# A change to a kernel

A Trainium2 kernel in raw Bass. Each change is traced through the code before it is run; then its result is given, and at the end why.

## The inputs

From the reference program:

~~~python
D_MODEL = 1024
BATCH = 1
SEQ = 512
DEPTH = 2
DEC_BATCH = 8
DEC_SEQ = 1
PAST_LEN = 1024
PAGE_SIZE = 128
N_MIXERS = 2
N_GLA_LAYERS = (DEPTH + 1) // 2
N_NSA_LAYERS = DEPTH // 2
D_FF = 4 * D_MODEL
EPS = 1e-6
GLA_HEADS = 4
GLA_DK_TOT = D_MODEL // 2
GLA_DV_TOT = D_MODEL
GLA_DK = GLA_DK_TOT // GLA_HEADS
GLA_DV = GLA_DV_TOT // GLA_HEADS
GLA_GATE_RANK = 16
GLA_TAU = 16.0
GLA_CHUNK = 64
GLA_IN = 2 * GLA_DK_TOT + 2 * GLA_DV_TOT + GLA_GATE_RANK
NSA_HEADS = 16
NSA_KV_HEADS = 4
NSA_GROUP = NSA_HEADS // NSA_KV_HEADS
HEAD_DIM = D_MODEL // NSA_HEADS
NSA_QD = NSA_HEADS * HEAD_DIM
NSA_KVD = NSA_KV_HEADS * HEAD_DIM
NSA_IN = NSA_QD + 6 * NSA_KVD + 3 * NSA_HEADS
L_CMP = 32
CMP_STRIDE = 16
CMP_HIDDEN = 4 * HEAD_DIM
L_SLC = 64
SLC_RATIO = L_SLC // CMP_STRIDE
N_SEL = 16
WINDOW = 512
NSA_QBLOCK = 64
ROT_DIM = HEAD_DIM // 4
ROPE_THETA = 500000.0
kernel_name = 'gla_nsa_hybrid_step'
~~~

The reference program's inputs, by name, type and shape:

~~~text
x_prompt: float32 [1, 512, 1024]
x_sample: float32 [8, 1, 1024]
state_gla: float32 [1, 8, 4, 128, 256]
cache_k_cmp: float32 [1, 80, 128, 4, 64]
cache_v_cmp: float32 [1, 80, 128, 4, 64]
cache_k_slc: float32 [1, 80, 128, 4, 64]
cache_v_slc: float32 [1, 80, 128, 4, 64]
cache_k_win: float32 [1, 8, 512, 4, 64]
cache_v_win: float32 [1, 8, 512, 4, 64]
page_table: int32 [8, 8]
norm_mix: float32 [2, 1024]
norm_mlp: float32 [2, 1024]
mlp_up: float32 [2, 1024, 4096]
mlp_down: float32 [2, 4096, 1024]
gla_w_in: float32 [1, 1024, 3088]
gla_w_gate2: float32 [1, 16, 512]
gla_b_gate: float32 [1, 512]
gla_g_out: float32 [1, 256]
gla_w_out: float32 [1, 1024, 1024]
nsa_w_in: float32 [1, 1024, 2608]
nsa_b_gate: float32 [1, 48]
nsa_g_q: float32 [1, 64]
nsa_g_k: float32 [1, 3, 64]
nsa_g_kcmp: float32 [1, 64]
nsa_cmp_pe: float32 [1, 2, 32, 64]
nsa_cmp_w1: float32 [1, 2, 32, 64, 256]
nsa_cmp_b1: float32 [1, 2, 256]
nsa_cmp_w2: float32 [1, 2, 256, 64]
nsa_w_out: float32 [1, 1024, 1024]
~~~

## The kernel

This version passes the check below. Parts that the changes do not touch are left out, as marked.

~~~python
import numpy as np
import concourse.bass as bass
from concourse import mybir
from contextlib import ExitStack
F32 = mybir.dt.float32
F32R = mybir.dt.float32r
BF16 = mybir.dt.bfloat16
I32 = mybir.dt.int32
ALU = mybir.AluOpType
ACT = mybir.ActivationFunctionType
AX = mybir.AxisListType
D = 1024
NP = 512
NS = 8
T = NP + NS
# ... lines 16 to 19 left out
TT = NP // 128
# ... lines 21 to 27 left out
HD = 64
KV, GQ = 4, 4
PAST = 1024
PAGE = 128
WIN = 512
CS = 16
NB = PAST // CS - 1
# ... lines 35 to 45 left out
KV_FIRST, KV_LAST = (0, 1, 2, 3, 4, 5, 8, 9), (6, 7, 10, 11)
KOFF = [TT * SUB * (s * (s + 1) // 2) for s in range(NSUB + 1)]
# ... lines 48 to 52 left out
    at = 0
# ... lines 54 to 62 left out
    at = 0
# ... lines 64 to 69 left out
def trunk(nc, ins, outs):
    ctx = ExitStack()
    with ctx:
# ... lines 73 to 79 left out
        phase = blocks[-1][0]
        mem_base = nc.sbuf_base - 4 * TOTAL
        at = {}
# ... lines 83 to 95 left out
        ring = carve("ring", 2 * 4096).rearrange("p (s c n) -> p s c n", s=2, c=8)
# ... lines 97 to 110 left out
        def part(name, start, *shape):
            return nc.alloc_sbuf_tensor_at(name, [128, *shape], F32R, offset=mem_base + 4 * start)
# ... lines 113 to 172 left out
        nq = carve("nq", DC * T).rearrange("p (c t) -> p c t", t=T)
        nk = carve("nk", 4 * T).rearrange("p (c t) -> p c t", t=T)
# ... lines 175 to 177 left out
        kc = carve("kc", 2 * 9 * (NB + 2)).rearrange("p (c b n) -> p c b n", c=2, b=9)
# ... lines 179 to 199 left out
        w1 = cols("ring", 4096, 4096).rearrange("p (j n) -> p j n", j=16)
        w1_part = [part("w1_high", at["no"][0], 16, 256), part("w1_rest", at["ring"][0], 16, 256)]
        ws_part = [part("ws_high", at["xT"][0], 8, 256), part("ws_rest", at["xT"][0] + 2048, 8, 256)]
        xt_raw = [cols("lq", 768 * b, 768) for b in range(2)]
        ws_raw = [cols("lq", 1536 + 256 * b, 256) for b in range(2)]
        xt_high = [part(f"xt_high{b}", at["kvt"][0] + 1536 * 2 * b, 768) for b in range(3)]
        xt_rest = [part(f"xt_rest{b}", start, 768)
# ... lines 207 to 212 left out
        assert at["nq"][0] == phase and 6 * T % 8 == 0 and at["kc"][1] >= 1024 + 8
        pw_part = [[part("pw_high0", wk + 10 * T, DC, 128), part("pw_rest0", wk + 10 * T + 1024, DC, 128)],
                   [part("pw_high1", phase + 6 * T, DC, 128), part("pw_rest1", -(-at["kc"][0] // 8) * 8, DC, 128)]]
        pw_late = [part("pw_late_high", at["xT"][0] + 2048, DC, 128), pw_part[1][1]]
# ... lines 217 to 221 left out
        pct = W(5376, 2 * 256).rearrange("p (s e q) -> p s e q", s=2, e=2)
        small = W(6640, 64)
        ptt = [kvt[:, 0:TT, start:start + 256].rearrange("p k (a q) -> p k a q", a=2) for start in (0, 256, 512, 1024)]
# ... lines 225 to 232 stand in the diff
        kt4 = [[W(2048, 1024), W(3072, 1024)], [W(6400, 1024), columns_of(at["rstd"][0], 1024)]]
        lq4 = lq[:, 0:512].rearrange("p (x b r) -> p x b r", x=2, b=NS)
        fold = W(7432, 32)
# ... lines 236 to 238 left out
        scm = W(5888, NB)
# ... lines 240 to 247 left out
        prob = cols("nq", 0, (CS + RT) * 128).rearrange("p (s g o x h) -> p s g o x h", g=4, o=2, x=2, h=8)
        prob_cmp = cols("nq", (CS + RT) * 128, 256).rearrange("p (y g o x h) -> p y g o x h", y=2, g=4, o=2, x=2, h=8)
        prob_new = cols("nq", (CS + RT + 2) * 128, 256).rearrange("p (x n) -> p x n", x=2)
        o_rows = W(2048, 1024)
        assert 3072 + DC * T <= 7504
        no_part = [part("no_high", wk + 3072, DC, T), part("no_rest", at["no"][0], DC, T)]
        no_high_w = [part(f"no_w_high{j}", at[name][0] + offset, DC, 128)
# ... lines 255 to 266 left out
        x_in = [sem(f"x_in{half}") for half in range(2)]
# ... lines 268 to 323 left out
        roped = sem("roped")
# ... lines 325 to 333 left out
        pe_sum_ready = sem("pe_sum_ready")
        w1_high_ready, w1_sum_rest_ready = sem("w1_high_ready"), sem("w1_sum_rest_ready")
        rows_in = [sem(f"rows_in{p}") for p in range(2)]
        st_copied = sem("st_copied")
        xt_odd_high_ready, xt_dif_rest_ready = sem("xt_odd_high_ready"), sem("xt_dif_rest_ready")
# ... lines 339 to 343 left out
        vc_ready = sem("vc_ready")
        vcz_lq_zero = sem("vcz_lq_zero")
        lq_ready = sem("lq_ready")
# ... lines 347 to 351 left out
        ks_zero_ready, ks_high_ready, qk_ready = sem("ks_zero_ready"), sem("ks_high_ready"), sem("qk_ready")
# ... lines 353 to 379 left out
        def product(name, s):
            assert name not in turn
            turn[name] = (s, count[s])
            count[s] += 1
# ... lines 384 to 409 left out
        for what, n in GLA_STEPS:
# ... lines 411 to 418 left out
        chunks = [("kv", j) for j in KV_FIRST] + [("q", c) for c in range(DC)] + [("kv", j) for j in KV_LAST]
        kv_turned = {j: n + 1 for n, j in enumerate(KV_FIRST + KV_LAST)}
        is_roped = [kind == "q" or j in ROPED for kind, j in chunks]
        turned = [sum(is_roped[:n]) for n in range(len(chunks) + 1)]
# ... lines 423 to 434 left out
        product(("ms", 2), 2)
        for what, n in steps():
            product((what, n), {"z": n % 2, "nm": 2, "sw": 3, "tok": 3, "gt": 0, "gates": 1}[what])
# ... lines 438 to 467 left out
        copied, split_from, split_into, hid_count = {}, {}, {}, {}
        n_act = n_dve = n_hid = 0
        for what, r, sp in compression_steps():
# ... lines 471 to 476 left out
            elif what == "xs":
                n_act += 1
                n_dve += 1
                split_into[r, sp] = (n_act, n_dve)
# ... lines 481 to 489 left out
        for what, r, sp in compression_steps():
            if what == "pb":
                product(("pb", r), 2)
            elif what == "x":
                product(("xt2", r, sp), 2 + sp % 2)
# ... lines 495 to 501 stand in the diff
            yield "prep", 0
            yield "rest", 0
            yield "cs", 0
            yield "cw", 0
            for u in range(UNITS + LAG + 1):
# ... lines 507 to 515 left out
                if u % 8 == 5 and j < GROUPS:
                    yield "cw", j
                    yield "rest", j
# ... lines 519 to 526 left out
        for what, n in attention_steps():
            if what in ("cs", "ct", "s", "t", "ao"):
                product((what, n), {"cs": CMP_BANK, "ct": CMP_BANK, "s": n % 2, "t": 2, "ao": OUT_BANK}[what])
# ... lines 530 to 536 left out
        product("d_slc", 0)
        product("d_win", 1)
        for m in range(24):
            if m == 10:
                product("imp", 2)
            product(("d_kt", m), 2 + m % 2)
        for m in range(4):
            product(("d_pt", m), 2 + (m + 1) % 2)
        product("d_o", 0)
        product("d_ot", 1)
        for n in range(DC):
            product(("nout", n), 2 + n % 2)
        mlp_products(1)
        for c in range(DC):
            product(("yt", c), c % 4)
# ... lines 552 to 597 left out
        def _(sp):
# ... lines 599 to 602 left out
            for half in range(2):
                n = slice(512 * half, 512 * half + 512)
                sp.dma_start(xin[:, :, n], ins["x_prompt"][:, :, n].rearrange("o (t p) n -> p (o t) n", p=128))\
                    .then_inc(x_in[half], 16)
# ... lines 607 to 658 left out
            for kv in range(2):
                if kv == 0:
                    sp.wait_ge(tile_used[1], (TILE_NSA_OUT - 1) // 2)
                else:
                    sp.wait_ge(w1_sum_rest_ready, 24)
                    sp.wait_ge(pe_sum_ready, 1)
# ... lines 665 to 696 left out
        def _(pool):
# ... lines 698 to 706 left out
            def decay_keys(h):
                pool.wait_ge(dif_exp, h + 1)
                pool.wait_ge(gz_ready, 2 * GH)
                for s in range(NSUB):
                    w = SUB * (s + 1)
                    part = kp2[:, h % 2, KOFF[s]:KOFF[s + 1]].rearrange("p (c j) -> p c j", c=TT)
# ... lines 713 to 715 left out
            def gla_weights_rest(n):
# ... lines 717 to 719 left out
                nc.gpsimd.tensor_tensor(gw_rest2[:, t % 2, :, columns], ring[:, t % 2, :, columns], high.bitcast(F32),
                                        ALU.subtract).then_inc(gw_rest_ready, 1)
# ... lines 722 to 731 left out
            def out_weights_rest(n):
                s, columns = (TILE_GLA_OUT + n // 4) % 2, slice(128 * (n % 4), 128 * (n % 4) + 128)
                pool.wait_ge(ow_high_ready, n + 1)
                nc.gpsimd.tensor_tensor(gw_rest2[:, s, :, columns], ring[:, s, :, columns],
                                        go_high_w[n % 4][:, :, :].bitcast(F32), ALU.subtract).then_inc(ow_rest_ready, 1)
# ... lines 737 to 769 left out
            def projection_rest(n):
                pool.wait_ge(pw_high_ready, n + 1)
                if n == len(chunks):
                    nc.gpsimd.tensor_tensor(pw_part[0][1][:, :, 0:48], wgate, pw_part[0][0][:, :, 0:48].bitcast(F32),
                                            ALU.subtract).then_inc(pw_rest_ready, 1)
                    return
                t = TILE_NSA_IN + n // 4
                high, rest = projection_parts(n)
                nc.gpsimd.tensor_tensor(rest[:, :, :], ring[:, t % 2, :, 128 * (n % 4):128 * (n % 4) + 128],
                                        high[:, :, :].bitcast(F32), ALU.subtract).then_inc(pw_rest_ready, 1)
# ... lines 780 to 785 left out
            for c in range(DC // 2):
                pool.wait_ge(mixed_high_ready, DC + c + 1)
                nc.gpsimd.tensor_tensor(u_part[1][:, c, :], hT[:, c, :], u_part[0][:, c, :].bitcast(F32),
                                        ALU.subtract).then_inc(mixed_rest_ready[0], 1)
# ... lines 790 to 802 left out
            for r in range(10):
# ... lines 804 to 806 left out
                for sp in range(8):
# ... lines 808 to 810 left out
                    if (r, sp) == (0, 2):
                        pool.wait_ge(roped, turned[len(chunks)])
# ... lines 813 to 833 left out
            for what, n in attention_steps():
                if what == "prep":
                    for e in range(2):
                        last = nc.gpsimd.memset(ks_rest[e][:, n // 4, :, 128 * (n % 4):128 * (n % 4) + 128].bitcast(F32), 0.0)
                    last.then_inc(ks_zero_ready, 1)
# ... lines 839 to 855 left out
            pool.wait_ge(lq_ready, 2)
            nc.gpsimd.memset(cols("nq", 0, (CS + RT + 2) * 128), 0.0).then_inc(prob_zero, 1)
# ... lines 858 to 860 left out
            for n in range(DC):
                s, columns = (TILE_NSA_OUT + n // 4) % 2, slice(128 * (n % 4), 128 * (n % 4) + 128)
                pool.wait_ge(ow_high_ready, DC + n + 1)
                nc.gpsimd.tensor_tensor(gw_rest2[:, s, :, columns], ring[:, s, :, columns],
                                        no_high_w[n % 4][:, :, :].bitcast(F32), ALU.subtract).then_inc(ow_rest_ready, 1)
# ... lines 866 to 875 left out
        def _(act):
# ... lines 877 to 904 left out
            for c in range(DC):
# ... lines 906 to 910 left out
                if c == 4:
                    act.wait_ge(gla_small_in, 48)
                    nc.scalar.activation(wgr_part[0][:, :, :], wgr, ACT.Copy).then_inc(wgr_high_ready, 1)
# ... lines 914 to 944 left out
            for n in range(20):
# ... lines 946 to 968 left out
                elif n == 19:
                    nc.scalar.activation(gvd_part[0:NS, :], gvd, ACT.Copy).then_inc(gv_ready, 1)
# ... lines 971 to 975 left out
            def out_weights_high(n):
                nc.scalar.activation(go_high_w[n % 4][:, :, :], ring[:, (TILE_GLA_OUT + n // 4) % 2, :,
                                                                    128 * (n % 4):128 * (n % 4) + 128],
                                     ACT.Copy).then_inc(ow_high_ready, 1)
# ... lines 980 to 989 left out
            for what, h in GLA_STEPS:
                if what == "kt":
# ... lines 992 to 994 left out
                    nc.scalar.activation(kdt2[:, h % 2, :, :], ps[:, 0, :].rearrange("p (c k) -> p c k", c=TT),
                                         ACT.Copy).then_inc(kt_ready, 1)
# ... lines 997 to 1002 left out
                elif what == "o":
                    ps, fr = await_product(act, ("o", h))
                    nc.scalar.activation(go[:, 2 * h:2 * h + 2, 0:NP], ps[:, :, :], ACT.Copy).then_inc(go_ready, 1)
                    act.wait_ge(go_ready, h + 1 + (h == GH - 1))
                    act.sem_inc(fr, 1)
                elif what == "dd":
                    act.wait_ge(od_full, 2)
                    nc.scalar.activation(od_rows, slot[3][:, 1, 0:DV], ACT.Copy).then_inc(ogd_ready, 1)
# ... lines 1011 to 1022 left out
                elif what == "sq":
                    nc.scalar.activation(osq, go[:, 2 * h:2 * h + 2, 0:NP], ACT.Square).then_inc(osq_ready, 1)
                    if h == GH - 1:
                        out_high(2)
                        act.wait_ge(ogd_ready, 2)
                        nc.scalar.activation(go_part[0][:, :, NP:T], go[:, :, NP:T], ACT.Copy).then_inc(heads_high_ready, 1)
# ... lines 1029 to 1056 left out
            def projection_high(n):
                if n == len(chunks):
                    act.wait_ge(nsa_small_in, 48)
                    nc.scalar.activation(pw_part[0][0][:, :, 0:48], wgate, ACT.Copy).then_inc(pw_high_ready, 1)
# ... lines 1061 to 1066 left out
                nc.scalar.activation(projection_parts(n)[0][:, :, :], ring[:, t % 2, :, 128 * (n % 4):128 * (n % 4) + 128],
                                     ACT.Copy).then_inc(pw_high_ready, 1)
            def nsa_out_weights_high(n):
                nc.scalar.activation(no_high_w[n % 4][:, :, :], ring[:, (TILE_NSA_OUT + n // 4) % 2, :,
                                                                    128 * (n % 4):128 * (n % 4) + 128],
                                     ACT.Copy).then_inc(ow_high_ready, 1)
            def feed_forward(layer, x_before):
                base = TILE_FF1 if layer else TILE_FF0
                def weights_high(i, k):
# ... lines 1076 to 1078 left out
                    nc.scalar.activation(w_part[k % 4][0][:, :, :], ring[:, s, :, 128 * (k % 4):128 * (k % 4) + 128],
                                         ACT.Copy).then_inc(w_high_ready, 1)
# ... lines 1081 to 1085 left out
                for c in range(DC):
# ... lines 1087 to 1096 left out
                    nc.scalar.activation(h_part[0][:, c, :], gx2[:, c % 2, :], ACT.Copy).then_inc(h_high_ready, 1)
# ... lines 1098 to 1100 left out
                def panel(i, last):
                    for n in range(BLOCKS):
# ... lines 1103 to 1114 left out
                        if n < DC:
                            act.wait_ge(usq_ready, done)
                            nc.scalar.activation(u_part[0][:, n, :], usq2[:, n % 2, :], ACT.Copy)\
# ... lines 1118 to 1125 left out
            for c in range(DC):
                act.wait_ge(h_ready, DC + c + 1)
                nc.scalar.activation(u_part[0][:, c, :], hT[:, c, :], ACT.Copy).then_inc(mixed_high_ready, 1)
# ... lines 1129 to 1137 left out
            for n, (kind, j) in enumerate(chunks):
                ps, fr = await_product(act, ("z", n))
                if n >= 4 and turned[n - 3]:
                    act.wait_ge(roped, turned[n - 3])
                if is_roped[n]:
                    nc.scalar.activation(halves(sq4[:, n % 4, :]), tok(ps), ACT.Square)
                nc.scalar.activation(halves(z4[:, n % 4, :]), tok(ps), ACT.Copy).then_inc(z_ready, 1)
                act.wait_ge(z_ready, n + 1)
                act.sem_inc(fr, 1)
                if n + 2 <= len(chunks):
# ... lines 1148 to 1152 left out
            act.wait_ge(roped, turned[len(chunks) - 3])
            nc.scalar.activation(halves(z4[0:48, 0, :]), tok(ps)[0:48, :, :], ACT.Copy).then_inc(z_ready, 1)
            act.wait_ge(z_ready, len(chunks) + 1)
            act.sem_inc(fr, 1)
# ... lines 1157 to 1162 stand in the diff
                if what == "x":
                    if g == 0:
                        if sp == 0:
# ... lines 1166 to 1170 left out
                        nc.scalar.activation(w1_part[0][:, sp::8, :], w1[:, sp::8, :], ACT.Copy).then_inc(w1_high_ready, 1)
                    ps, fr = await_product(act, ("xt2", r, sp))
                    if 8 * r + sp >= 2:
                        i = 8 * r + sp - 2
                        act.wait_ge(xt_dif_rest_ready, split_into[i // 8, i % 8][1])
                    odd = ps[:, 0, 1:512:2] if g < 4 else ps[:, 0, 0:128]
                    nc.scalar.activation(xt_raw[sp % 2][:, 0:256 if g < 4 else 128], odd, ACT.Copy)\
                        .then_inc(xt_odd_high_ready, 1)
                    if g == 0:
                        act.wait_ge(w1_sum_rest_ready, 24 * kv + 3 * sp + 1)
                        nc.scalar.activation(ws_part[0][:, sp, :], ws_raw[sp % 2], ACT.Copy).then_inc(w1_high_ready, 1)
                elif what == "xs":
                    i = 8 * r + sp
                    if g < 4:
                        act.wait_ge(xt_dif_rest_ready, split_from[r, sp])
                    else:
                        act.wait_ge(xt_odd_high_ready, copied[r, sp])
                    act.sem_inc(free[where(("xt2", r, sp))[0]], 1)
                    if i >= 3:
# ... lines 1190 to 1195 stand in the diff
                        act.wait_ge(full[3], where(("c", r - 1))[1] + 1)
                    middle = middle_bank(r).rearrange("p (c j) -> p c j", c=2)
                    nc.scalar.activation(hid.rearrange("p c m n -> p c (m n)").rearrange("p c (j x) -> p c j x", x=2),
                                         middle.unsqueeze(3).to_broadcast([128, 2, 256, 2]), ACT.Copy).then_inc(hid_ready, 1)
# ... lines 1200 to 1215 left out
                elif what == "c" and kv == 0:
# ... lines 1217 to 1220 left out
                    nc.scalar.activation(kcx[:, 0:w], ps[:, 0, 0:w], ACT.Copy)
# ... lines 1222 to 1231 left out
            def exps_behind():
                held = None
                for step in attention_steps():
# ... lines 1235 to 1238 left out
                    else:
                        yield step
                        if step[0] == "t" and held:
                            yield held
# ... lines 1243 to 1259 stand in the diff
                elif what == "s":
                    t = unit(n)[1]
                    w = 128 * (t + 1)
# ... lines 1263 to 1274 left out
                elif what == "t":
# ... lines 1276 to 1282 left out
                    nc.scalar.activation(ptt[n % 4][:, 0:t + 1, :, :].rearrange("p k a q -> p a k q"),
                                         ps[:, :, 0:128 * (t + 1)].rearrange("p a (k q) -> p a k q", q=128),
                                         ACT.Copy).then_inc(pt_ready, 1)
                    act.wait_ge(pt_ready, n + 1)
                    act.sem_inc(fr, 1)
                elif what == "ct":
# ... lines 1289 to 1291 left out
                    nc.scalar.activation(pct[:, n % 2, :, :], ps[:, 0, 0:256].rearrange("p (e q) -> p e q", e=2),
                                         ACT.Copy).then_inc(pct_ready, 1)
# ... lines 1294 to 1300 left out
            for m in range(24):
# ... lines 1302 to 1306 left out
                nc.scalar.activation(kt4[m // 2 % 2][m % 2], ps.rearrange("p a n -> p (a n)"), ACT.Copy).then_inc(kt_ready, 1)
                act.wait_ge(kt_ready, GH + m + 1)
                act.sem_inc(fr, 1)
                if m == 2:
                    exp_rows(0, 0, scm, NB)
# ... lines 1312 to 1331 left out
            for c in range(DC):
                nc.scalar.activation(no_part[0][:, c, 0:NP], no[:, c, 0:NP], ACT.Copy).then_inc(heads_high_ready, 1)
# ... lines 1334 to 1339 left out
            nc.scalar.activation(no_part[0][:, :, NP:T], no[:, :, NP:T], ACT.Copy).then_inc(heads_high_ready, 1)
            feed_forward(1, X_FF0)
        @block.vector
        def _(dve):
# ... lines 1344 to 1422 left out
            def decay_exponents(h):
# ... lines 1424 to 1435 left out
                for s in range(NSUB):
                    w = SUB * (s + 1)
                    ref = SUB * s + SUB // 2 - 1
                    part = kp2[:, h % 2, KOFF[s]:KOFF[s + 1]].rearrange("p (c j) -> p c j", c=TT)
# ... lines 1440 to 1489 left out
            for what, n in GLA_STEPS:
# ... lines 1491 to 1526 left out
                elif what == "sq" and n == GH - 1:
                    dve.wait_ge(heads_high_ready, 3)
                    nc.vector.tensor_tensor(go_part[1][:, 4:6, 0:NP], go[:, 4:6, 0:NP], go_part[0][:, 4:6, 0:NP].bitcast(F32),
                                            ALU.subtract).then_inc(go_rest_ready["heads"], 1)
                    dve.wait_ge(heads_high_ready, 4)
                    nc.vector.tensor_tensor(go_part[1][:, :, NP:T], go[:, :, NP:T], go_part[0][:, :, NP:T].bitcast(F32),
                                            ALU.subtract).then_inc(go_rest_ready["decode"], 1)
# ... lines 1534 to 1538 left out
            def add_to_x(name, before, layer):
                for c in range(DC):
# ... lines 1541 to 1550 left out
                    nc.vector.tensor_tensor(h_part[1][:, c, :], gx2[:, c % 2, :], h_part[0][:, c, :].bitcast(F32),
                                            ALU.subtract).then_inc(h_rest_ready, 1)
# ... lines 1553 to 1555 left out
            def weights_rest(layer, i, k):
# ... lines 1557 to 1560 left out
                nc.vector.tensor_tensor(w_part[k % 4][1][:, :, :], ring[:, s, :, 128 * (k % 4):128 * (k % 4) + 128],
                                        w_part[k % 4][0][:, :, :].bitcast(F32), ALU.subtract).then_inc(w_rest_ready, 1)
# ... lines 1563 to 1565 left out
            def feed_forward(layer, before):
# ... lines 1567 to 1570 left out
                def panel(i, last):
                    for n in range(BLOCKS):
# ... lines 1573 to 1587 left out
                        if n < DC:
                            dve.wait_ge(u_high_ready, done)
                            nc.vector.tensor_tensor(u_part[1][:, n, :], u, u_part[0][:, n, :].bitcast(F32),
                                                    ALU.subtract).then_inc(u_rest_ready, 1)
# ... lines 1592 to 1599 left out
            for c in range(DC // 2, DC):
                dve.wait_ge(mixed_high_ready, DC + c + 1)
                nc.vector.tensor_tensor(u_part[1][:, c, :], hT[:, c, :], u_part[0][:, c, :].bitcast(F32),
                                        ALU.subtract).then_inc(mixed_rest_ready[1], 1)
# ... lines 1604 to 1609 left out
            def add_rotated(n):
                kind, j = chunks[n]
                dve.wait_ge(cos_ready, turned[n] + 1)
                if kind == "q":
                    dst = nq[:, j, :]
                elif j < 4:
                    dst = z4[:, n % 4, :]
                else:
                    dst = nk[:, {4: 0, 5: 1, 8: 2, 9: 3}[j], :]
                nc.vector.tensor_tensor(dst, sq4[:, n % 4, :], z4[:, n % 4, :], ALU.add).then_inc(roped, 1)
            k = 0
            for what, n in steps():
                kind, j = chunks[n]
# ... lines 1623 to 1630 left out
                elif what == "sw":
# ... lines 1632 to 1634 left out
                    if n + 1 == len(chunks) or not is_roped[n + 1]:
# ... lines 1636 to 1646 left out
            dve.sem_inc(fr, 1)
            dve.sem_inc(gate_biased, 1)
            dve.wait_ge(bf_ready, 3)
            for x in xt_raw:
# ... lines 1651 to 1656 stand in the diff
                if what == "pb":
                    ps, fr = await_product(dve, ("pb", r))
                    nc.vector.tensor_tensor(hid_bias[:, 2 * r:2 * r + 2], ps[:, 0, 0:2],
                                            P("cmp_b1")[:, 2 * r:2 * r + 2], ALU.add).then_inc(bias_ready, 1)
                    dve.wait_ge(bias_ready, r + 1)
                    dve.sem_inc(fr, 1)
                elif what == "x":
                    if g == 0:
                        dve.wait_ge(w1_in, 16 * (kv + 2))
                        nc.vector.tensor_tensor(ws_raw[sp % 2], w1[:, sp, :], w1[:, sp + 8, :], ALU.add)\
                            .then_inc(w1_sum_rest_ready, 1)
                    if r in (1, 4) and (r, sp) != (1, 7):
# ... lines 1669 to 1679 left out
                        if sp == (6 if r == 1 else 7):
                            dve.sem_inc(pe_sum_ready, 1)
                    if g < 4:
# ... lines 1683 to 1685 left out
                        nc.vector.tensor_tensor(xt_raw[sp % 2][:, 256:512], ps[:, 0, 0:512:2], odd, ALU.subtract)
                        nc.vector.tensor_tensor(xt_raw[sp % 2][:, 512:767], ps[:, 0, 2:512:2], odd[:, 0:255], ALU.subtract)\
                            .then_inc(xt_dif_rest_ready, 1)
                    if g == 0:
                        dve.wait_ge(w1_high_ready, 16 * kv + 2 * sp + 1)
                        nc.vector.tensor_tensor(w1_part[1][:, sp::8, :], w1[:, sp::8, :],
                                                w1_part[0][:, sp::8, :].bitcast(F32), ALU.subtract).then_inc(w1_sum_rest_ready, 1)
                        dve.wait_ge(w1_high_ready, 16 * kv + 2 * sp + 2)
                        nc.vector.tensor_tensor(ws_part[1][:, sp, :], ws_raw[sp % 2],
                                                ws_part[0][:, sp, :].bitcast(F32), ALU.subtract).then_inc(w1_sum_rest_ready, 1)
                elif what == "xs":
                    i, w = 8 * r + sp, tokens_of(r)[1]
# ... lines 1698 to 1703 stand in the diff
                    ends = slot[where(("hid", r))[0]].rearrange("p c (x j) -> p c j x", x=2)
                    nc.vector.tensor_tensor(sums, ends, sums, ALU.add).then_inc(hid_ready, 1)
                elif what == "ht":
                    hidden = slot[where(("hid", r))[0]]
                    dve.wait_ge(full_mm, 8 * r + 8)
# ... lines 1709 to 1714 stand in the diff
                    for p in range(2):
                        v = lambda a: a[:, w // 2 * p:w // 2 * (p + 1)].rearrange("p (b n) -> p b n", n=nb)
                        if g < 4:
                            last = nc.vector.scalar_tensor_tensor(kc[:, p, 2 * g:2 * g + 2, 0:nb], v(kcx), P("g_kc"), v(kcr),
                                                                  ALU.mult, ALU.mult)
                            continue
                        for e in range(2):
                            r = slice(64 * e, 64 * e + 64)
# ... lines 1723 to 1725 left out
                elif what == "c" and kv == 1:
# ... lines 1727 to 1731 left out
                        for q in range(GQ):
                            ins_ = nc.vector.tensor_copy(vcz[32 * q:32 * q + NBP, :, q, :],
                                                         ps[0:NBP, 0, 0:256].rearrange("p (h d) -> p h d", h=KV))
# ... lines 1735 to 1772 stand in the diff
                    sc = ps[:, 0, 0:2 * GQ * CW].rearrange("p (e g n) -> p e g n", e=2, g=GQ)
                    spread = lambda a: a.unsqueeze(3).to_broadcast([128, 2, GQ, CW])
                    link(nc.vector.tensor_reduce(cw[0], sc, AX.X, ALU.max))
                    link(nc.vector.tensor_scalar(cw[0], cw[0], -1e20, None, ALU.max))
                    if n:
                        dve.wait_ge(full[CMP_BANK], where(("ct", n - 1))[1] + 1)
                    nc.vector.tensor_tensor(pcs, sc, spread(cw[0]), ALU.subtract).then_inc(c_diff, 1)
# ... lines 1780 to 1808 left out
            for p in range(2):
                grid = lq[:, 256 * p:256 * p + 288].rearrange("q (g x) -> q g x", x=72)[:, :, 0:64]\
                    .rearrange("q g (o r) -> q g o r", o=2)
                for e in range(2):
                    last = nc.vector.tensor_copy(grid[64 * e:64 * e + 64, :, :, 4 * e:4 * e + 4],
                                                 nq[64 * e:64 * e + 64, 4 * p:4 * p + 4, NP:T].rearrange(
                                                     "q h (g o) -> q g o h", o=2))
            last.then_inc(lq_ready, 1)
# ... lines 1817 to 1880 left out
            for c in range(DC):
                dve.wait_ge(heads_high_ready, GH + 2 + c + 1)
                nc.vector.tensor_tensor(no_part[1][:, c, 0:NP], no[:, c, 0:NP], no_part[0][:, c, 0:NP].bitcast(F32),
                                        ALU.subtract).then_inc(no_rest_ready, 1)
# ... lines 1885 to 1900 left out
            nc.vector.tensor_tensor(no_part[1][:, :, NP:T], no[:, :, NP:T], no_part[0][:, :, NP:T].bitcast(F32),
                                    ALU.subtract).then_inc(no_rest_ready, 1)
# ... lines 1903 to 1913 left out
        def _(pe):
            mm = nc.tensor.matmul
            ident = C("ident")
            def dense(ps, weights, moving, chunks, wait=None):
# ... lines 1918 to 1977 left out
            for n in range(20):
# ... lines 1979 to 1983 left out
                for k in range(DC):
                    high, rest = gw_high2[:, q % 2, k, :], gw_rest2[:, q // 2, k, 256 * (q % 2):256 * (q % 2) + 256]
# ... lines 1986 to 2105 left out
            for what, n in steps():
# ... lines 2107 to 2118 left out
                elif what == "sw":
                    pe.wait_ge(normed, turned[n] + 1)
                    ps, fu = claim(pe, ("sw", n))
                    dense(ps, lambda k: C("swap"), lambda k: z4[:, n % 4, :], 1).then_inc(fu, 1)
                elif what == "gt":
                    pe.wait_ge(pw_rest_ready, len(chunks) + 1)
                    ps, fu = claim(pe, ("gt", 0))
                    split_products(ps, [w[:, :, 0:48] for w in pw_part[0]], u_part).then_inc(fu, 1)
                elif what == "gates":
                    pe.wait_ge(z_ready, len(chunks) + 1)
# ... lines 2129 to 2134 left out
                else:
                    if is_roped[n]:
                        pe.wait_ge(roped, turned[n] + 1)
# ... lines 2138 to 2143 left out
            for what, r, sp in compression_steps():
# ... lines 2145 to 2148 left out
                if what == "pb":
                    pe.wait_ge(pe_sum_ready, r + 1)
# ... lines 2151 to 2162 left out
                elif what in ("ma", "mb"):
                    b = (8 * r + sp) % 3
                    terms = ((0, 0), (0, 1), (1, 0))
                    if what == "ma":
                        if sp == 0:
                            psh, fuh = claim(pe, ("hid", r))
                        pe.wait_ge(xt_dif_rest_ready, split_into[r, sp][1])
                        if g == 0:
                            pe.wait_ge(w1_sum_rest_ready, 24 * kv + 3 * sp + 3)
                    if g == 4:
                        half = int(what == "mb")
                        for wp, xp in terms:
                            last = mm(psh[:, 0, 0:256], xt_part[xp][b][:, half:half + 128],
                                      w1_part[wp][:, 8 * half + sp, :], start=sp == 0 and half == 0 and wp == xp,
                                      stop=sp == 7 and half == 1 and wp == 1)
                    elif what == "ma":
                        for c in range(2):
                            for half in range(2):
                                for wp, xp in terms:
                                    last = mm(psh[:, c, 256 * half:256 * half + 256],
                                              w1_part[wp][:, 8 * half + sp, 128 * c:128 * c + 128],
                                              xt_part[xp][b][:, 256 + 256 * half:512 + 256 * half],
                                              start=sp == 0 and half == 0 and wp == xp, stop=sp == 7 and wp == 1,
# ... lines 2186 to 2220 left out
                    last.then_inc(fu, 1)
                elif what == "cn":
                    pe.wait_ge(kcz_ready, r + 1)
# ... lines 2224 to 2230 stand in the diff
            pe.wait_ge(free[3], before_attention)
            for what, n in attention_steps():
                if what == "cs":
# ... lines 2234 to 2238 left out
                    for g in range(GQ):
                        last = mm(sc.rearrange("p (e g n) -> p e g n", e=2, g=GQ)[:, :, g, :],
                                  nq[:, 4 * p + g, 128 * t:128 * t + 128], kcz[:, p, :], start=False, stop=g == GQ - 1,
# ... lines 2242 to 2250 left out
                elif what == "s":
                    p, t, g, e = unit(n)
                    w = 128 * (t + 1)
                    if n % 8 == 0:
                        j = n // 8
                        pe.wait_ge(ks_high_ready, 4 * j + 4)
                        pe.wait_ge(qk_ready, 6 * j + 6)
                    ps, fu = claim(pe, ("s", n))
                    scores = both_kinds(ps, t)
                    kinds = [slice(0, 2)] if t < 2 else [slice(0, 1), slice(1, 2)]
                    for part in (ks_high, ks_rest):
                        for a in kinds:
                            mm(scores[:, a, :], qs[:, n // 8 % 2, e, g, :], part[e][:, p, a, 0:w], start=part is ks_high,
# ... lines 2264 to 2269 left out
                elif what == "t":
                    pe.wait_ge(p_ready, n + 1)
                    ps, fu = claim(pe, ("t", n))
                    for a in range(2):
                        for k in range(unit(n)[1] + 1):
# ... lines 2275 to 2280 stand in the diff
                    p, t, g, _ = unit(2 * n)
                    pe.wait_ge(pt_ready, 2 * n + 2)
                    for e in range(2):
# ... lines 2284 to 2298 left out
            pe.wait_ge(lq_ready, 2)
# ... lines 2300 to 2302 left out
            jobs = [(g, half) for g in range(4) for half in range(2)] + [(g, 2) for g in range(4)]
            def turn_keys(m):
                (g, half), p = jobs[m // 2], m % 2
                if half == 0 and p == 0:
                    pe.wait_ge(slc_in[g % 2], 16 * (g // 2 + 1))
                if half == 2 and p == 0:
# ... lines 2309 to 2313 left out
                src = (win_keys[g] if half == 2 else slc_rows[g]).rearrange("q (s x) -> q s x", x=256)
                for s in range(8):
                    s8 = s if half == 2 else 8 * half + s
# ... lines 2317 to 2319 left out
                if p == 1 and half:
                    pe.wait_ge(fu, where(("d_kt", m))[1] + 1)
                    pe.sem_inc(wrows_used if half == 2 else srows_used, 1)
            turn_keys(0)
            turn_keys(1)
            for g in range(4):
                for p in range(2):
                    for o in range(2):
                        r = 64 * o + 32 * p
                        last = mm(psw[r:r + 32, 1, 0:NB + 2], lq4[:, p, 2 * g + o, :], kc[:, p, 2 * g + o, :],
                                  start=g == 0, stop=g == 3, skip_group_check=True)
            last.then_inc(small_full, 1)
            for n, (g, half) in enumerate(jobs):
                if n == 4:
                    pe.wait_ge(imp_ready, 1)
                    ps, fu = claim(pe, "imp")
                    mm(ps[:, 0, 0:NB], C("group"), scm, start=True, stop=True).then_inc(fu, 1)
# ... lines 2337 to 2340 left out
                out = psw[:, 0, :] if half == 2 else psl[:, half, :]
# ... lines 2342 to 2371 left out
            own = lambda p: p[:, g, :, :, :].rearrange("p o x h -> p (o x h)")
# ... lines 2373 to 2416 left out
def constants():
# ... lines 2418 to 2425 left out
    half = HD // 8
# ... lines 2427 to 2503 left out
~~~

## The check

Each version is built for the chip and then run in the instruction-level simulator with its race detector on. The run must end, and the outputs must be finite and agree with the reference within bounds. A version can fail by a data race, a semaphore race, a deadlock, NaN or inf, wrong values, a read of memory that it has not written, or a refusal by the build. The simulator fills memory that was never written with NaN and refuses most reads of bytes that still belong to an earlier tile. The race detector takes semaphore waits and drains, with what follows from them, as order. Queue order serves between TensorE's matmuls and transposes, except in the row-tile case below; on another engine it does not order a compute instruction's write after an earlier compute instruction's read, whatever the distance. It also counts as data races, when nothing orders them, two engines on one PSUM bank and 32-partition quadrant, reads included; two matmuls from different row tiles of one tiling mode into one bank and quadrant; and two Pool instructions in which different Q7 cores both read or both write the same 16 partitions, the cores being counted from each operand's start partition. A wait on an engine's compute instruction covers its earlier compute instructions. Most reads of SBUF or PSUM bytes last written under another tensor's name are refused, padding included.

## Change 1, to the kernel above

~~~diff
--- before.py
+++ after.py
@@ -225,8 +225,8 @@
         kcz = kc[:, :, 8, 0:2 * CW]
         vcz = columns_of(at["rstd"][0], 2 * 2 * GQ * HD).rearrange("p (h g d) -> p h g d", h=KV, g=GQ)
         qs = part("qs", at["lq"][0], 2, 2, GQ, 128)
-        ks_high = [part(f"ks_high{e}", at["ring"][0] + 2048 * e, 2, 2, 512) for e in range(2)]
-        ks_rest = [part(f"ks_rest{e}", at["ring"][0] + 4096 + 2048 * e, 2, 2, 512) for e in range(2)]
+        ks_high = [part(f"ks_high{e}", at["ring"][0] + 4096 + 2048 * e, 2, 2, 512) for e in range(2)]
+        ks_rest = [part(f"ks_rest{e}", at["ring"][0] + 2048 * e, 2, 2, 512) for e in range(2)]
         slc_rows = [cols("hT", 0, 4096), cols("xT", 0, 4096), cols("ring", 0, 4096), cols("kvt", 0, 4096)]
         win_rows = [cols("kvt", 4096, 2048), W(0, 2048), cols("hT", 0, 2048), cols("hT", 2048, 2048)]
         win_keys = [cols("ring", 4096, 2048), cols("ring", 6144, 2048)] + win_rows[0:2]
@@ -495,7 +495,7 @@
             elif what == "ma" and sp == 0:
                 product(("hid", r), r % 2)
             elif what in ("c", "cn"):
-                product((what, r), 3)
+                product((what, r), 2 if r == 9 else 3)
         UNITS = DC * 2 * TT
         GROUPS = UNITS // 8
         def attention_steps():
@@ -1157,6 +1157,12 @@
             act.wait_ge(gate_biased, 1)
             nc.scalar.activation(gates[:, 0:TT, :], gates[:, 0:TT, :], ACT.Sigmoid)
             nc.scalar.activation(gates[0:NS, TT, :], gates[0:NS, TT, :], ACT.Sigmoid).then_inc(gates_ready, 1)
+            def keys_high(n):
+                p, q = n // 4, slice(128 * (n % 4), 128 * (n % 4) + 128)
+                for e in range(2):
+                    for half in (e, 1 - e):
+                        nc.scalar.activation(ks_high[e][64 * half:64 * half + 64, p, :, q],
+                                             nk[64 * e:64 * e + 64, p::2, q], ACT.Copy).then_inc(ks_high_ready, 1)
             for what, r, sp in compression_steps():
                 kv, g = r // 5, r % 5
                 rows_turned = (8 if g < 4 else 2) * HH
@@ -1190,6 +1196,11 @@
                         act.wait_ge(full_mm, i - 2)
                     w = tokens_of(r)[1]
                     nc.scalar.activation(xt_high[i % 3][:, 0:w], xt_raw[sp % 2][:, 0:w], ACT.Copy).then_inc(xt_odd_high_ready, 1)
+                    if (r, sp) == (9, 7):
+                        act.wait_ge(w1_sum_rest_ready, 48)
+                        act.wait_ge(pe_sum_ready, 2)
+                        act.wait_ge(roped, turned[len(chunks)])
+                        keys_high(0)
                 elif what == "g" and g < 4:
                     await_product(act, ("hid", r))
                     if r:
@@ -1243,17 +1254,10 @@
                             held = None
             for what, n in exps_behind():
                 if what == "prep":
-                    p, t = n // 4, n % 4
-                    q = slice(128 * t, 128 * t + 128)
                     if n == 0:
                         act.wait_ge(full_mm, 80)
-                        act.wait_ge(w1_sum_rest_ready, 48)
-                        act.wait_ge(pe_sum_ready, 2)
-                        act.wait_ge(roped, turned[len(chunks)])
-                    for e in range(2):
-                        for half in (e, 1 - e):
-                            nc.scalar.activation(ks_high[e][64 * half:64 * half + 64, p, :, q],
-                                                 nk[64 * e:64 * e + 64, p::2, q], ACT.Copy).then_inc(ks_high_ready, 1)
+                    else:
+                        keys_high(n)
                 elif what == "cs":
                     act.wait_ge(c_diff, n + 1)
                     nc.scalar.activation(pcs, pcs, ACT.Exp, scale=HD ** -0.5).then_inc(c_exp, 1)
@@ -1651,6 +1655,26 @@
                 link(nc.vector.tensor_copy(x[:, 766:768], cols("zerosb", 0, 2)))
             dve.wait_ge(cmp_out, CMP_OUT)
             link(nc.vector.memset(kcz, 0.0))
+            def queries_high(n):
+                p, x, q = n // 4, n % 2, slice(128 * (n % 4), 128 * (n % 4) + 128)
+                for e in range(2):
+                    own = slice(64 * e, 64 * e + 64)
+                    nc.vector.tensor_copy(qs[own, x, e, :, :], nq[own, 4 * p:4 * p + 4, q]).then_inc(qk_ready, 1)
+            def queries_rest(n):
+                p, x, q = n // 4, n % 2, slice(128 * (n % 4), 128 * (n % 4) + 128)
+                dve.wait_ge(qk_ready, 6 * n + 2)
+                for e in range(2):
+                    own, other = slice(64 * e, 64 * e + 64), slice(64 - 64 * e, 128 - 64 * e)
+                    nc.vector.tensor_tensor(qs[other, x, e, :, :], nq[own, 4 * p:4 * p + 4, q],
+                                            qs[own, x, e, :, :].bitcast(F32), ALU.subtract).then_inc(qk_ready, 1)
+            def keys_rest(n):
+                p, q = n // 4, slice(128 * (n % 4), 128 * (n % 4) + 128)
+                dve.wait_ge(ks_zero_ready, n + 1)
+                dve.wait_ge(ks_high_ready, 4 * n + 4)
+                for e in range(2):
+                    own = slice(64 * e, 64 * e + 64)
+                    nc.vector.tensor_tensor(ks_rest[e][own, p, :, q], nk[own, p::2, q],
+                                            ks_high[e][own, p, :, q].bitcast(F32), ALU.subtract).then_inc(qk_ready, 1)
             for what, r, sp in compression_steps():
                 kv, g = r // 5, r % 5
                 nb = NB if g < 4 else NBP
@@ -1698,6 +1722,10 @@
                     dve.wait_ge(xt_odd_high_ready, split_into[r, sp][0])
                     nc.vector.tensor_tensor(xt_rest[i % 3][:, 0:w], xt_raw[sp % 2][:, 0:w],
                                             xt_high[i % 3][:, 0:w].bitcast(F32), ALU.subtract).then_inc(xt_dif_rest_ready, 1)
+                    if (r, sp) == (9, 7):
+                        dve.wait_ge(roped, turned[len(chunks)])
+                        dve.wait_ge(xt_dif_rest_ready, split_into[9, 7][1])
+                        queries_high(0)
                 elif what == "g" and g < 4:
                     dve.wait_ge(hid_ready, hid_count[r] - 2)
                     sums = hid.rearrange("p c m n -> p c (m n)").rearrange("p c (j x) -> p c j x", x=2)
@@ -1709,6 +1737,15 @@
                     if r == 9:
                         dve.wait_ge(full[0], where(("hid", 4))[1] + 1)
                     nc.vector.tensor_copy(hid_rows, hidden[:, 0, 0:256]).then_inc(hid_rows_ready, 1)
+                    if r == 9:
+                        queries_rest(0)
+                        keys_rest(0)
+                    else:
+                        dve.wait_ge(roped, turned[len(chunks)])
+                        for p in range(2):
+                            for x in range(2):
+                                last = nc.vector.tensor_copy(kc[:, p, 0:NS, NB + x], nk[:, 2 * x + p, NP:T])
+                        last.then_inc(lq_ready, 1)
                 elif what == "cn":
                     w = 252 if g < 4 else 2 * NBP
                     reciprocal_root(kcr[:, 0:w])
@@ -1735,38 +1772,20 @@
                     ins_.then_inc(vc_ready, 1)
                     dve.wait_ge(vc_ready, g + 1)
                     dve.sem_inc(fr, 1)
-            dve.wait_ge(roped, turned[len(chunks)])
-            for p in range(2):
-                for x in range(2):
-                    last = nc.vector.tensor_copy(kc[:, p, 0:NS, NB + x], nk[:, 2 * x + p, NP:T])
-            last.then_inc(lq_ready, 1)
             dve.wait_ge(gates_ready, 1)
             cw = [W(6704 + 8 * i, 8).rearrange("p (e g) -> p e g", e=2) for i in range(3)]
             for what, n in attention_steps():
                 if what == "prep":
-                    p, t, x = n // 4, n % 4, n % 2
-                    q = slice(128 * t, 128 * t + 128)
                     if n == 0:
                         dve.wait_ge(full_mm, 80)
-                    elif n >= 2:
+                        continue
+                    if n >= 2:
                         dve.wait_ge(full[1], where(("s", 8 * n - 9))[1] + 1)
                         dve.wait_ge(full[0], where(("s", 8 * n - 10))[1] + 1)
-                    for e in range(2):
-                        own = slice(64 * e, 64 * e + 64)
-                        nc.vector.tensor_copy(qs[own, x, e, :, :], nq[own, 4 * p:4 * p + 4, q]).then_inc(qk_ready, 1)
-                    dve.wait_ge(qk_ready, 6 * n + 2)
-                    for e in range(2):
-                        own, other = slice(64 * e, 64 * e + 64), slice(64 - 64 * e, 128 - 64 * e)
-                        nc.vector.tensor_tensor(qs[other, x, e, :, :], nq[own, 4 * p:4 * p + 4, q],
-                                                qs[own, x, e, :, :].bitcast(F32), ALU.subtract).then_inc(qk_ready, 1)
-                elif what == "rest":
-                    p, q = n // 4, slice(128 * (n % 4), 128 * (n % 4) + 128)
-                    dve.wait_ge(ks_zero_ready, n + 1)
-                    dve.wait_ge(ks_high_ready, 4 * n + 4)
-                    for e in range(2):
-                        own = slice(64 * e, 64 * e + 64)
-                        nc.vector.tensor_tensor(ks_rest[e][own, p, :, q], nk[own, p::2, q],
-                                                ks_high[e][own, p, :, q].bitcast(F32), ALU.subtract).then_inc(qk_ready, 1)
+                    queries_high(n)
+                    queries_rest(n)
+                elif what == "rest" and n:
+                    keys_rest(n)
                 elif what == "cs":
                     t, p = n % 4, n // 4
                     ps, fr = await_product(dve, ("cs", n))
@@ -2224,7 +2243,6 @@
                     ps, fu = claim(pe, ("cn", r))
                     mm(ps[:, 0, 0:2 * w], C("mean_h"), kcq[:, 0:2 * w], start=True, stop=True).then_inc(fu, 1)
             pe.wait_ge(kc_ready, 5)
-            pe.wait_ge(vc_ready, 5)
             pe.wait_ge(mask_ready, 1)
             pe.wait_ge(roped, turned[len(chunks)])
             pe.wait_ge(kvt_ready, 12)
@@ -2275,6 +2293,8 @@
                             last = nc.tensor.transpose(ps[:, a, 128 * k:128 * k + 128], pst[:, n % PST, a, 128 * k:128 * k + 128], ident)
                     last.then_inc(fu, 1)
                 elif what == "ao":
+                    if n == 0:
+                        pe.wait_ge(vc_ready, 5)
                     pso, fuo = claim(pe, ("ao", n))
                     pe.wait_ge(pct_ready, n + 1)
                 elif what == "pv":
~~~

### Trace

1. Hunks in order.
- `ks_high` and `ks_rest` exchange halves of `ring`: high at +4096..8191, rest at +0..4095.
- `product` puts ("c", 9) in slot 2, others stay in 3.
- ACT gets `keys_high(n)`; call 0 moves to `xs` (9,7) with three waits. Attention keeps `full_mm` 80 and calls for n >= 1.
- DVE gets `queries_high`, `queries_rest`, `keys_rest`. Call 0 of the first is at `xs` (9,7), of the others at `ht` 9.
- The `kc` decode columns and the first `lq_ready` move to the other `ht`.
- DVE attention skips n = 0.
- PE's `vc_ready` 5 moves from before attention to `ao` 0.

2. New bytes of `ks_high`. `w1 = cols("ring", 4096, 4096)` is the raw weight, and `w1_rest` is at ring +0, 16·256 = 4096 floats. So `ks_high` (two times 2048) lies exactly on raw w1, and `ks_rest` exactly on `w1_rest`. Can `keys_high(0)` hit a raw w1 still in use? PE's `ma`/`mb` read only the split parts (`w1_part`, `ws_part`), not raw w1. The raw readers are ACT's high copy, DVE's sum and rest, and the pe sums. DVE increments `w1_sum_rest_ready` three times per sp, 24 per kv, so 48 is after all of them; the rest subtraction itself waits on ACT's `w1_high_ready`. The pe sums end at r = 4, sp 7, where `pe_sum_ready` becomes 2. ACT waits on 48 and 2 before the write. The overwrite is ordered after every raw read.

3. Could those ACT waits block? The 48 is reached at r = 5, `pe_sum_ready` 2 at r = 4, and `roped` is complete with the projections. DVE has passed these places before (9,7), and none needs ACT's later work. They are met.

4. The source `nk` and the destination halves: `keys_high(0)` writes four pieces, both halves of both e, [64, 2, 128]. The first `s` unit has t = 0, w = 128, so PE reads columns 0:128 of p = 0, all written under `ks_high`. PE waits `ks_high_ready` 4 at n = 0. Call n then gives 4n + 4, as before. One SBUF input per ACT copy, so nothing new about operands.

5. `qs` bytes. x = 0 takes 2·4·128 = 1024 floats at lq +0. `xt_raw` is at 0..767 and 768..1535, `ws_raw` at 1536 and up. The last readers of `xt_raw[1]` and `xt_raw[0]` are the high copies on ACT and the rest subtractions on DVE at sp 7 and 6. DVE waits `xt_odd_high_ready` to `split_into[9,7][0]`, which is ACT's last copy and covers its earlier ones, then `xt_dif_rest_ready` to `split_into[9,7][1]`, its own last subtraction. That second wait matters, since DVE queue order would not order the write after the read. Both are present. No further `x` follows (9,7).

6. `qk_ready` arithmetic. Call 0: high gives 1, 2; `queries_rest` waits 2, gives 3, 4; `keys_rest` gives 5, 6. PE waits 6 at n = 0. For n = 1, high gives 8 and the wait is 6·1 + 2 = 8. For n = 7, wait 44 and end 48. All increments come from DVE in the same sequence.

7. `keys_rest(0)` writes `ks_rest` on `w1_rest`, which PE reads in `ma`/`mb` through r = 9. At `ht` the line `dve.wait_ge(full_mm, 8 * r + 8)` gives 80 for r = 9, all 80 steps. DVE's subtraction is ordered. It also waits `ks_zero_ready` 1 and `ks_high_ready` 4.

8. Pool's memset of `ks_rest` n = 0 now writes `w1_rest` as well. Printed, it has no wait inside the loop; lines 813 to 833 before it are left out. Before the change the memset landed on raw w1, which needs only the 48 and 2. Is there a `full_mm` 80 on Pool? The deciding lines are left out. The same lines also decide whether Pool waits on something DVE does after `ht` 9, which would close a cycle with `ks_zero_ready` 1. Neither fault can be asserted from what is printed; this stays the main uncertainty.

9. The `kc` columns. `ht` reads `hidden[:, 0, 0:256]`, the row form that only g = 4 produces, so r is 4 or 9 and the `else` runs once, at r = 4. It writes kc[:, p, 0:8, NB + x]; the `cn` writes go to columns 0:nb of the same rows and `kcz` is row 8, so they are disjoint. `pw_rest1` overlapped kc, but the gate product, last of the projections, was consumed before `gate_biased`, and `kcz` is already zeroed after it. `lq_ready` becomes 1 there and 2 after the `lq` grid; PE and Pool wait 2. Both increments are DVE's, so the count means the same thing.

10. Loop variables: the `else` branch rebinds p and x, and no later printed line of that iteration uses them. `kv`, `g`, `r` are intact.

11. Slot 2 for ("c", 9). The last earlier user is `xt2` (9,6), freed at ACT's `xs`. The claim comes in the same order as `product`. DVE takes the slot from `await_product` and increments the returned `fr`, so the free count moves to slot 2 too. The next user, ("t", 0), claims slot 2 and waits for that. The fixed `full[3]` wait in ACT's `g` uses `where(("c", r - 1))` with r at most 8, so never c 9. `before_attention` is computed in left-out lines; printed uses do not contradict it.

12. Moved `vc_ready` 5. What did it order at the start of attention? vcz reads: they occur in `pv`, and `ao` 0, which comes before the first `pv`, now waits 5 first. PSUM: c 9 is read by DVE in slot 2, while `cs` uses the bank guarded by `free[3]` and `s` slots 0 and 1, each by its claim. The trouble of two engines in one bank × quadrant, which the Trainium skill's PSUM page calls a collision, needs a shared bank, and c 9 in slot 2 shares none with `cs` or `s`. Had c 9 stayed in 3, `before_attention` would have waited for it anyway. DVE consumes `cs` only after c 9 in its own stream, and needs no PE progress past c 9 for that.

13. Removed DVE order: `full_mm` 80 remains in prep 0 and in `ht`. The `roped` wait for `nq`/`nk` is now at `ht` 4 and at (9,7). For n = 1 the x = 1 half (lq 1024..2047) covers part of `xt_raw[1]` and `ws_raw`; `ws_raw` was last read at g = 0 of kv 1, and the subtraction reading it counted in the 48 behind ACT's wait, while DVE's own is followed by waits on ACT's copies that depended on later DVE work. `keys_rest(0)` has also waited on `ks_high_ready`, behind that 48.

14. Weighing. Every printed new access closes; the riskiest seen is `qs` over `xt_raw`, closed by `dve.wait_ge(xt_dif_rest_ready, split_into[9, 7][1])` with the ACT wait above it. The unprinted Pool wait before the `ks_rest` memset is the residue: if it falls short, the failure would be a data race with PE on `w1_rest`. The forecast is a pass.

Verdict before the run: it passes the check (chance of passing: 66 in 100).

### Result

The version passed the check. It also gave the right result on a Trainium2 chip.

## Why change 1 passed

A near version failed with a data race:

~~~text
RaceCondition: Single-core race (core 0)
WRITE(qs_92) without proper synchronization with prior op READ(phase) which is DVE instruction #829, but this WRITE is only synchronized with DVE instructions through #828.
Prior Instruction I-5563 : DVE TensorTensor wait:S[xt_odd_high_ready]>=159 out=[dt.float32r@xt_rest0_84_set:[[768, 128], [1, 128]]] in=[dt.float32@phase_set+21984:[[32480, 128], [1, 128]], dt.float32@xt_high0_81_set:[[768, 128], [1, 128]]] op=AluOpType.subtract  update:S[xt_dif_rest_ready]++1
[cut]
~~~

From that version to this one:

~~~diff
--- before.py
+++ after.py
@@ -1725,4 +1725,5 @@
                     if (r, sp) == (9, 7):
                         dve.wait_ge(roped, turned[len(chunks)])
+                        dve.wait_ge(xt_dif_rest_ready, split_into[9, 7][1])
                         queries_high(0)
                 elif what == "g" and g < 4:
~~~

The most exposed access is `queries_high(0)`, which now runs on DVE directly after the last split subtraction. For x = 0, `qs` covers floats 0..1023 of `lq`. These overlay `xt_raw[0]` (0..767) and part of `xt_raw[1]` (768..1535). DVE's subtractions for (9,6) and (9,7) read those buffers.

The check's rule is that DVE queue order does not order a write after an earlier read. `dve.wait_ge(xt_dif_rest_ready, split_into[9, 7][1])` supplies the order: it waits for the (9,7) subtraction, and a wait on an engine's compute instruction covers its earlier compute instructions. ACT's reads of `xt_raw` are covered by the wait on `xt_odd_high_ready` to `split_into[9,7][0]`, ACT's last copy.

The near version differs by that one line. Its message names WRITE(`qs_92`) against DVE #829, I-5563, which writes `xt_rest0`. Since 78 % 3 = 0 and 79 % 3 = 1, with the wait value 159 fitting i = 78, this is the (9,6) subtraction reading `xt_raw[0]`. The write was ordered only through #828. The write is likely the e = 0 copy, whose floats 0..511 lie wholly in `xt_raw[0]`. Whether the near version goes wrong on a chip was not run.

The trace in hindsight. Step 5 decided it: it found the overlay of `qs` on `xt_raw` and named the same-engine wait that the near version lacks. Step 8 rested on left-out Pool lines; the pass shows no race between the moved `ks_rest` memset and PE's reads of `w1_rest`, and no deadlock there, though the ordering line stays unprinted. Step 11 left `before_attention` open, and step 12 guessed at it; the pass shows no fault from either.

To carry over. When a write is hoisted to sit right after reads of a scratch buffer that it overlays under another name, check for a completion wait on the last such read, even where reader and writer are both on DVE.
